# A change to a kernel

A Trainium2 kernel in Tile. Each change is traced through the code before it is run; then its result is given, and at the end why.

## The inputs

From the reference program:

~~~python
D_MODEL = 1024
BATCH = 1
SEQ = 1024
DEPTH = 1
CHUNK = 64
SUB = 16
N_SUB = CHUNK // SUB
EPS = 1e-6
A_HEADS = 8
A_DK = 128
A_KEY = A_HEADS * A_DK
A_DV = D_MODEL // A_HEADS
B_HEADS = 4
B_KEY = D_MODEL // 2
B_DK = B_KEY // B_HEADS
B_DV = D_MODEL // B_HEADS
B_RANK = 16
B_GATE_NORM = 16.0
C_HEADS = 8
C_DK = 128
C_KEY = C_HEADS * C_DK
C_DV = D_MODEL // C_HEADS
C_CONV = 4
C_QKV = 2 * C_KEY + D_MODEL
D_FF = 4 * D_MODEL
N_BRANCH = 3
SPLITS = (A_KEY, A_KEY, D_MODEL, D_MODEL,
          B_KEY, B_KEY, D_MODEL, B_RANK, D_MODEL,
          C_QKV, C_HEADS, C_HEADS, D_MODEL,
          N_BRANCH * D_MODEL)
N_IN = 2 * A_KEY + 2 * D_MODEL + 2 * B_KEY + 2 * D_MODEL + B_RANK + C_QKV + 2 * C_HEADS + D_MODEL + N_BRANCH * D_MODEL
_first_inputs = first_inputs
_narrow_inputs = first_inputs
D_MIX = D_MODEL
HEAD_DIM = 64
A_WIDTH = 3 * D_MIX // 8
A_HEADS_2 = A_WIDTH // HEAD_DIM
A_BLOCK = 128
B_WIDTH = 3 * D_MIX // 8
B_HEADS_2 = B_WIDTH // HEAD_DIM
def setup_inputs(seed=0):
    out = dict(first_inputs(seed))
    for name, value in second_inputs(seed + 1).items():
        if name != "x":
            out[name + "_2"] = value
    return out
def setup_inputs(seed=0):
    import zlib
    import numpy as np
    out = dict(_drawn_inputs(seed))
    spreads = {}
    factors = {'norm_mix_g_2': 8.0,
     'a_v_norm_g_2': 8.0,
     'a_spatial_w_2': 2.679,
     'a_spatial_b_2': 8.0,
     'b_conv_b_2': 8.0,
     'b_rg_w_2': 8.0,
     'b_rg_b_2': 64.0,
     'b_ig_w_2': 7.202,
     'b_ig_b_2': 64.0,
     'b_lambda_2': 4.785,
     'c_a_re_2': 64.0,
     'c_a_im_2': 39.048,
     'c_log_dt_2': 6.667,
     'c_b_re_2': 58.112,
     'c_b_im_2': 59.992,
     'c_c_re_2': 57.696,
     'c_c_im_2': 60.248,
     'c_glu_w_2': 7.092,
     'c_glu_b_2': 8.0,
     'mix_out_norm_g_2': 8.0,
     'norm_ffn_g_2': 8.0,
     'router_group_w_2': 4.708,
     'router_group_b_2': 8.0,
     'router_expert_w_2': 5.799,
     'router_expert_b_2': 64.0,
     'expert_w_gate_2': 4.708,
     'expert_w_up_2': 4.353,
     'expert_w_down_2': 4.366,
     'final_norm_g_2': 8.364}
    for name, (base, spread) in spreads.items():
        noise = np.random.default_rng([zlib.crc32(name.encode()), seed]).standard_normal(out[name].shape)
        drawn = base * np.exp(spread * noise) if base else spread * noise
        out[name] = jnp.asarray(drawn.astype(out[name].dtype))
    for name, factor in factors.items():
        out[name] = (out[name] * factor).astype(out[name].dtype)
    return out
~~~

## The kernel

This version passes the check below. Parts that the changes do not touch are left out, as marked.

~~~python
import math
from contextlib import ExitStack
import concourse.bass as bass
import concourse.tile as tile
from concourse import mybir
from concourse._compat import with_exitstack
import concourse._compat as _compat
def _quiet(msg, *args, **kwargs):
    pass
_compat.warn_once_per_call_stack = _quiet
_compat.log.warn_once_per_call_stack = _quiet
F32 = mybir.dt.float32
# ... lines 13 to 16 left out
OP = mybir.AluOpType
# ... lines 18 to 24 left out
T = 1024
D = 1024
NT = 8
EPS = 1e-6
PASSES = ((0, 0), (0, 1), (1, 0))
ORDER = [4 * g + j for j in range(4) for g in range(4)]
def bcast_rows(ap, n, parts=128):
    return bass.AP(tensor=ap.tensor, offset=ap.offset, ap=[[0, parts], [1, n]])
class Kern:
    PRI, PRC = 4000, 8000
    AHEAD = 6
    W_Q0, W_LV, W_S, W_FI, W_T, W_H, W_BI = 2.79, 2.35, 1.0, 4.5, 1.69, 1.6, 40.0
    W_FL, W_PC, W_R, W_FB, W_F0, W_D = 13.26, 16.93, 1.0, 21.76, 18.6, 5.0
    B_RAW, B_TE, LATE, B_RW, B_HL, ROUTE, EARLY = 2, 2, 2, 7, 10, 4, 6
    T_B, LEAD = 1, 3
    def __init__(s, ctx, tc, A, out, dbg):
        s.ctx, s.tc, s.nc, s.A, s.out, s.dbg = ctx, tc, tc.nc, A, out, dbg or {}
        s.clk = 0.0
        s.cst = ctx.enter_context(tc.tile_pool(name="cst", bufs=1))
# ... lines 44 to 51 left out
    def pool(s, name, side=None):
        return s.tc.tile_pool(name=name, bufs=1, side=side, reuse_waits="tile")
# ... lines 54 to 60 left out
    def psd(s):
        return s.pp.tile([128, 512], F32, name="pd", tag="pd", bufs=4)
    def psl(s):
        return s.pp.tile([128, 512], F32, name="pl", tag="pl", bufs=2)
    def pss(s):
        return s.pp.tile([128, 512], F32, name="ps", tag="ps", bufs=1)
    def pst(s):
        return s.pp.tile([128, 512], F32, name="pt", tag="pt", bufs=1)
    def consts(s):
        nc, cst = s.nc, s.cst
        with s.pool("cw") as w:
# ... lines 72 to 83 left out
            s.ident = cst.tile([128, 128], F32, name="ident")
# ... lines 85 to 105 left out
    def rsqrt(s, out, in_, scale, eps, n):
        nc = s.nc
        nc.vector.tensor_scalar(out, in_, scale, eps, op0=OP.mult, op1=OP.add)
        nc.gpsimd.tensor_tensor(out, out, s.mhalf[:, :n], op=OP.pow)
# ... lines 110 to 112 left out
    def piece(s, parts, k, at=None):
# ... lines 114 to 188 left out
    def drive(s, blocks, queues):
        cur, state = None, [None] * len(queues)
        while True:
            best, moved = None, False
            for n, q in enumerate(queues):
# ... lines 194 to 197 left out
                st = state[n]
# ... lines 199 to 240 left out
    def phase0(s, hT):
        nc, A = s.nc, s.A
# ... lines 243 to 255 left out
        for t in range(NT):
            nxt = norm(t + 1) if t < NT - 1 else None
# ... lines 258 to 264 left out
        nc, tc, A = s.nc, s.tc, s.A
# ... lines 266 to 285 left out
        free = s.free = dict(ic=4, ia=3, G=2, Gc=1, V=1)
# ... lines 287 to 289 left out
        on = s.on
# ... lines 291 to 379 left out
        nc, A, cst = s.nc, s.A, s.c1
# ... lines 381 to 407 left out
        s.on = {}
# ... lines 409 to 412 left out
    def small1(s, hT, w_in, QB):
        nc, A, cst, wk = s.nc, s.A, s.c1, s.wk
# ... lines 415 to 450 left out
        nc.scalar.activation(u, u, AF.Exp, scale=-1.0)
# ... lines 452 to 481 left out
        rw = s.wc.tile([64, 256], F32, name="rw", tag="oc", bufs=1)
# ... lines 483 to 487 left out
    def decay_b(s):
        nc, A, wk = s.nc, s.A, s.wk
# ... lines 490 to 493 left out
        for h in range(4):
# ... lines 495 to 497 left out
            for th in range(2):
# ... lines 499 to 501 left out
                mn.append(wk.tile([128, 512], F32, name="gmn", tag="tmp2", bufs=2))
# ... lines 503 to 554 left out
    def gla(s, qkf, key, j, vc, dv, gc, osc, first, flush):
        nc, wk, flag, free = s.nc, s.wk, s.flag, s.free
# ... lines 557 to 642 left out
        V = s.V
        S = None
        n = 512 // dv
        last = key == ("B", 3)
# ... lines 647 to 677 left out
        V = wk.tile([128, 8, 256], F32, name="V", tag="V", bufs=1)
# ... lines 679 to 736 left out
        nc.scalar.activation(acc, R, AF.Copy, scale=s.cw[:, 3, ci:ci + 1])
# ... lines 738 to 770 left out
    def prep_c(s, P):
# ... lines 772 to 778 left out
        be = s.wc.tile([128, 8, 128], F32, name="be", tag="be", bufs=1)
# ... lines 780 to 799 left out
        kT = s.wc.tile([128, T], F32, name="kT", tag="wc", bufs=3)
        for g in range(2):
            pt = s.pst()
            for c in range(4):
                s.tr(pt[:, c * 128:(c + 1) * 128], Kt[:, 4 * g + c], s.ident)
# ... lines 805 to 807 left out
        for dst, rhs in ((be, kT), (E, q)):
            for g in range(2):
                ps = s.pst()
                for c in range(4):
                    x = slice((4 * g + c) * 128, (4 * g + c + 1) * 128)
# ... lines 813 to 816 left out
            if dst is be:
                for b in range(4):
                    x = slice(32 * b, 32 * b + 32)
                    nc.scalar.dma_start(s.nb_d.rearrange("(c b) (j i) -> b j c i", b=4, i=32)[b], be[x, :, x])
        nc.vector.tensor_mul(q, q, br.rearrange("p c i -> p (c i)"))
        P.update(Kt=Kt, kT=kT, N=be, Q=E)
    def prep_v(s, P):
# ... lines 824 to 826 left out
        for g in range(2):
            pt = s.pst()
            for c in range(4):
                s.tr(pt[:, c * 128:(c + 1) * 128], v[:, (4 * g + c) * 128:(4 * g + c + 1) * 128], s.ident)
# ... lines 831 to 852 left out
    def inverse(s, P):
        nc, wk = s.nc, s.wk
        Y, N = s.Y, P["N"]
        for b in range(4):
            x = slice(32 * b, 32 * b + 32)
# ... lines 858 to 862 left out
        for g in range(2):
            pt = s.pst()
            for c in range(4):
                s.tr(pt[:, c * 128:(c + 1) * 128], Y[:, 4 * g + c], s.ident)
# ... lines 867 to 869 left out
        for a in (0, 64):
            b = a + 32
            xa, xb = slice(a, a + 32), slice(b, b + 32)
            ps = s.pst()
# ... lines 874 to 879 left out
            ps = s.pst()
# ... lines 881 to 886 left out
            if a == 0:
                ps = s.pst()
# ... lines 889 to 894 left out
        lo, up = slice(0, 64), slice(64, 128)
        ps = s.pst()
# ... lines 897 to 901 left out
        ps = s.pst()
# ... lines 903 to 907 left out
    def chain_c(s, P, flush):
# ... lines 909 to 926 left out
        for c in range(8):
            x = slice(c * 128, (c + 1) * 128)
            if c % 4 == 0:
                oc = s.wc.tile([128, 512], F32, name="oc", tag="oc", bufs=1)
            pb = s.pst()
# ... lines 932 to 948 left out
            mm(po, P["Q"][:, c], vn, stop=S is None)
# ... lines 950 to 971 left out
    def gain(s, pool, name):
        g = pool.tile([128, D], F32, name="gain", tag="gain", bufs=2)
        s.nc.scalar.dma_start(g, bcast_rows(s.A[name], D))
        return g
    def residual(s, pool, row, x_src, x_dst, gpost, gnext, hT, t, hr=2):
        nc = s.nc
        xt = pool.tile([128, D], F32, name="xr", tag="xr", bufs=2)
        nc.sync.dma_start(xt, x_src.rearrange("(t p) d -> t p d", p=128)[t])
        h = pool.tile([128, D], F32, name="hr", tag="hr", bufs=hr)
        st = pool.tile([128, 4], F32, name="st", tag="st", bufs=4)
        nc.scalar.activation(h, row, AF.Square, accum_out=st[:, 0:1])
        nc.vector.tensor_mul(row, row, gpost)
        s.rsqrt(st[:, 1:2], st[:, 0:1], 1.0 / D, EPS, 1)
        nc.vector.scalar_tensor_tensor(xt, row, st[:, 1:2], xt, op0=OP.mult, op1=OP.add)
        nc.sync.dma_start(x_dst.rearrange("(t p) d -> t p d", p=128)[t], xt)
        nc.scalar.activation(h, xt, AF.Square, accum_out=st[:, 2:3])
        s.rsqrt(st[:, 3:4], st[:, 2:3], 1.0 / D, EPS, 1)
        nc.vector.scalar_tensor_tensor(h, xt, st[:, 3:4], gnext, op0=OP.mult, op1=OP.mult)
        s.to_T(h, hT[t // 4], t % 4)
    def phase2(s, yT_d, x1_d):
        nc, tc, A = s.nc, s.tc, s.A
# ... lines 993 to 995 left out
        with s.pool("pw", "right") as pw, s.pool("p2") as pl:
            yT = s.yT
            W = []
            for k in range(8):
                for kw in {0: (0, 1, 2, 3), 4: (4, 5, 6, 7)}.get(k, ()):
                    W.append([s.piece([w[:, kw:kw + 1, nh * 512:(nh + 1) * 512]], 1,
                                      (pw, "wo", 13) if 2 * kw + nh < 13 else None) for nh in range(2)])
# ... lines 1003 to 1009 left out
            for t in range(8):
                o1 = pl.tile([128, D], F32, name="o1", tag="o1", bufs=3)
                ps = [s.psd(), s.psd()]
                for k in range(8):
                    for nh in range(2):
                        for i, (a, b) in enumerate(PASSES):
                            nc.tensor.matmul(ps[nh], yT[t // 4][:, a, k, (t % 4) * 128:(t % 4) * 128 + 128],
                                             W[k][nh][:, b, 0], start=(k == 0 and i == 0),
                                             stop=(k == 7 and i == 2))
                for nh in range(2):
                    nc.scalar.copy(o1[:, nh * 512:(nh + 1) * 512], ps[nh])
# ... lines 1021 to 1024 left out
    def phase3(s, hT, x1_d, x2_d):
        nc, tc, A = s.nc, s.tc, s.A
        up, down = A["w_up"][0], A["w_down"][0]
        dv = down.rearrange("(f p) n -> p f n", p=128)
        hN = [None, None]
        with s.pool("p3", "right") as pl, s.pool("p3a") as pa:
            ups = {}
            def expand(fb, at=(None,) * 4):
                U = ups[fb] = {}
                def ev(n, th, ps):
                    if th == 0:
                        U[n] = pl.tile([128, 2, T], F32R, name="uT", tag="uT", bufs=s.LATE * 2)
                    x = slice(th * 512, (th + 1) * 512)
# ... lines 1038 to 1043 left out
            def contract(fbs, P, t, nh):
                ps = s.psd()
# ... lines 1046 to 1052 left out
                o = acc[:, t, nh * 512:(nh + 1) * 512]
# ... lines 1054 to 1058 left out
            def rows(fb, nh, at=None):
                return [s.piece([dv[:, 2 * fb + k:2 * fb + k + 1, nh * 512:(nh + 1) * 512]], 1, at)
# ... lines 1061 to 1064 left out
            acc = pa.tile([128, 8, D], F32, name="acc")
            for fb in range(16 - s.LATE):
                if fb > 1:
                    s.dense_ch(hT, *expand(fb))
                for nh in range(2):
                    P = rows(fb, nh)
                    for t in range(8):
                        contract([fb], [P], t, nh)
# ... lines 1073 to 1078 left out
            with s.pool("p3b") as pb:
                gp = s.gain(pb, "ln_mlp_post")
                gn = s.gain(pb, "norm_mix_g_2")
                P = [[rows(fb, nh, (pb, "wd", 4 * s.LATE - 2) if nh == 0 or fb < 15 else None)
                      for fb in late] for nh in range(2)]
                for t in range(8):
                    for nh in range(2):
                        contract(late, P[nh], t, nh)
# ... lines 1087 to 1098 left out
    def s5_tables(s, pl):
        nc, A, cst = s.nc, s.A, s.cst
        V = nc.vector
# ... lines 1102 to 1107 left out
        pt = s.pst()
        for i in range(3):
            nc.tensor.transpose(pt[:, i * 8:(i + 1) * 8], src[:, i].rearrange("q g p -> q (g p)"),
                                s.ident[:8, :8])
        k = pl.tile([128, 20, 8], F32, name="s5k")
        V.tensor_copy(k[:, 0:3], pt[:, :24].rearrange("p (a q) -> p a q", a=3))
        are, aim, dt = k[:, 0], k[:, 1], k[:, 2]
# ... lines 1115 to 1118 left out
        V.tensor_scalar(t, th, 0.15915494309189535, None, op0=OP.mult)
        V.tensor_scalar(t, t, 12582912.0, None, op0=OP.add)
        V.tensor_scalar(t, t, 12582912.0, None, op0=OP.subtract)
# ... lines 1122 to 1125 left out
        nc.scalar.activation(sh, th, AF.Sin, scale=0.5)
        nc.scalar.activation(em, ex, AF.Tanh, scale=0.5)
        nc.scalar.activation(t, ex, AF.Exp)
        V.scalar_tensor_tensor(em, t, 1.0, em, op0=OP.add, op1=OP.mult)
        s.r8 = cst.tile([128, 8], F32, name="r8")
        nc.scalar.activation(s.r8, ex, AF.Exp, scale=8.0)
        V.tensor_mul(c1, sh, sh)
        V.tensor_scalar(c1, c1, -2.0, None, op0=OP.mult)
        P = pl.tile([128, 2, 9, 8], F32, name="s5P")
        re1, im1 = k[:, 14], k[:, 15]
        V.scalar_tensor_tensor(re1, c1, 1.0, em, op0=OP.add, op1=OP.mult)
        V.tensor_add(re1, re1, c1)
        V.scalar_tensor_tensor(im1, em, 1.0, sn, op0=OP.add, op1=OP.mult)
# ... lines 1139 to 1155 left out
        for n in (1, 2, 4):
            lo, hi = slice(1, n + 1), slice(n + 1, 2 * n + 1)
# ... lines 1158 to 1160 left out
        B = pl.tile([128, 4, 8, 16], F32, name="s5B")
# ... lines 1162 to 1173 left out
        pt = s.pst()
        for i in range(2):
            nc.tensor.transpose(pt[:, i * 128:(i + 1) * 128], Cn[:, i].rearrange("p g m -> p (g m)"),
                                s.ident)
# ... lines 1178 to 1195 left out
        for i in range(2):
            for g in range(2):
                pt = s.pst()
                for q in range(4):
                    nc.tensor.transpose(pt[:, q * 128:(q + 1) * 128],
                                        W[:, i, 4 * g + q].rearrange("p t c -> p (t c)"), s.ident)
# ... lines 1202 to 1205 left out
        for g4 in range(4):
            ps = s.psl()
            for gi in range(4):
                g = g4 * 4 + gi
                gg, q = divmod(g, 8)
                x = slice(gg * 64, gg * 64 + 64)
# ... lines 1212 to 1247 left out
    def phase4(s, hT, x2_d, x3_d, hn_d, next_pools):
        nc, tc, A = s.nc, s.tc, s.A
        pl = s.p4
        w = A["w_in_2"][0]
        GELU = AF.Gelu_apprx_tanh
        def t4(name):
            return pl.tile([128, T], F32, name=name, tag="q4", bufs=17)
# ... lines 1255 to 1277 left out
        nc.scalar.activation(z[:, 0], z[:, 0], AF.Exp, scale=-1.0)
# ... lines 1279 to 1300 left out
        def ev_b(base):
            def ev(n, th, ps):
                i = base + n
                x = slice(th * 512, (th + 1) * 512)
# ... lines 1305 to 1319 left out
        hs.append(s.rglru(pl, t4, bx[2], 2, cw, cb, rgb, igb, m4, gw))
        s.dense_ch(hT, s.wcols(w, (1280, 256)), ev_b(4))
        for m in range(3):
            nc.vector.tensor_mul(hs[m], hs[m], bg[m])
            yB.append(hs[m])
        yC = fin_c(dcol, glb)
        uv = {}
        def ev_a(base):
            def ev(n, th, ps):
                i = base + n
# ... lines 1330 to 1336 left out
        for g in range(2):
            pt = s.pst()
            for h in range(3):
                nc.tensor.transpose(pt[:, h * 128:(h + 1) * 128], ws[:, 3 * g + h], s.ident)
# ... lines 1341 to 1349 left out
        nc.scalar.dma_start(gv, bcast_rows(A["a_v_norm_g_2"], 384))
# ... lines 1351 to 1354 left out
        for b in range(8):
            pt = s.pst()
            for m in range(3):
                nc.tensor.transpose(pt[:, m * 128:(m + 1) * 128], uv[m][:, b * 128:(b + 1) * 128], s.ident)
            sq = pl.tile([128, 512], F32, name="vsq", tag="q2", bufs=3)
            nc.scalar.activation(sq[:, :384], pt[:, :384], AF.Square, accum_out=sv[:, b, 0:1])
            s.rsqrt(sv[:, b, 1:2], sv[:, b, 0:1], 1.0 / 384, EPS, 1)
# ... lines 1362 to 1366 left out
        for m in range(3):
            u = uv[3 + m]
            for g in range(2):
                ps = s.psl()
# ... lines 1371 to 1380 left out
            yA.append(u)
        s.project(t4, e9, yA, yB, yC, x2_d, x3_d, hn_d, next_pools)
    def rglru(s, pl, t4, x, m, cw, cb, rgb, igb, m4, gw):
        nc = s.nc
        c1 = slice(m, m + 1)
        xc = t4("xc")
        nc.vector.tensor_scalar(xc, x, cw[:, 3, c1], cb[:, 0, c1], op0=OP.mult, op1=OP.add)
        for i in range(1, 4):
            nc.vector.scalar_tensor_tensor(xc[:, i:], x[:, :T - i], cw[:, 3 - i, c1], xc[:, i:],
                                           op0=OP.mult, op1=OP.add)
        a, b = t4("lra"), t4("lrb")
        for th in range(2):
            xx = slice(th * 512, (th + 1) * 512)
            pr = s.psl()
            nc.tensor.matmul(pr, gw[:, 0, m], xc[:, xx], start=True, stop=True)
            pi = s.psl()
            nc.tensor.matmul(pi, gw[:, 1, m], xc[:, xx], start=True, stop=True)
            t = pl.tile([128, 512], F32, name="lrt", tag="q2", bufs=3)
            nc.scalar.activation(t, pr, AF.Tanh, scale=0.5, bias=rgb[:, 0, c1])
            ti = pl.tile([128, 512], F32, name="lri", tag="q2", bufs=3)
            nc.scalar.activation(ti, pi, AF.Tanh, scale=0.5, bias=igb[:, 0, c1])
            nc.vector.scalar_tensor_tensor(b[:, xx], ti, 1.0, xc[:, xx], op0=OP.add, op1=OP.mult)
            nc.scalar.activation(ti, t, AF.Tanh, scale=m4[:, c1], bias=m4[:, c1])
            nc.scalar.activation(a[:, xx], t, AF.Exp, scale=m4[:, c1], bias=m4[:, c1])
            nc.vector.tensor_mul(t, a[:, xx], a[:, xx])
            nc.vector.scalar_tensor_tensor(t, t, 1.0, ti, op0=OP.add, op1=OP.mult)
            nc.scalar.activation(t, t, AF.Sqrt, scale=-0.25)
# ... lines 1408 to 1410 left out
    def s5_front(s, pl, t4, e, cx):
        nc = s.nc
        V = nc.vector
# ... lines 1414 to 1421 left out
        for st in range(8):
            nc.scalar.dma_start(X[(7 - st) * 16:(8 - st) * 16], src[st])
# ... lines 1424 to 1430 left out
        for i in range(2):
            for g4 in range(2):
                ps = s.psl()
# ... lines 1434 to 1451 left out
        V.tensor_tensor_scan(U[0], Rf, a, 0.0, op0=OP.mult, op1=OP.add)
        V.tensor_tensor_scan(U[1], Rf, b, 0.0, op0=OP.mult, op1=OP.add)
        S = []
        for i in range(2):
            o = (a, b)[i]
            ov = o.rearrange("p (q n) -> p q n", q=8)
            z0, z1 = (Z[0], Z[1]) if i == 0 else (Z[1], Z[0])
            v3 = lambda x: x.rearrange("p (q n) -> p q n", q=8)[:, :, :127]
            nc.gpsimd.memset(ov[:, :, 0:1], 0.0)
            V.tensor_mul(v3(t), v3(z1), v3(U[1]))
            V.tensor_mul(ov[:, :, 1:], v3(z0), v3(U[0]))
            V.tensor_tensor(ov[:, :, 1:], ov[:, :, 1:], v3(t), op=OP.subtract if i == 0 else OP.add)
            S.append(ov)
        def back(dcol, glb):
# ... lines 1466 to 1469 left out
            for st in range(8):
                nc.scalar.dma_start(Tt[(7 - st) * 16:(8 - st) * 16, :, st * 16:],
                                    s.k_d[:, :, :(8 - st) * 16])
            y_d = s.dr.tile([8, 16, 16, 128], F32, name="s5y_d")
            for g4 in range(4):
                ps = s.psl()
                for gi in range(4):
# ... lines 1477 to 1479 left out
                    x = slice(gg * 64, gg * 64 + 64)
# ... lines 1481 to 1491 left out
            for g in range(2):
# ... lines 1493 to 1501 left out
                yg.append(yc)
            out = []
            for n in range(2):
                y = t4("s5out")
                yv = y.rearrange("p (n s) -> p s n", s=8)
                for th in range(2):
                    xx = slice(th * 512, (th + 1) * 512)
                    ps = s.psl()
# ... lines 1510 to 1513 left out
                    nc.scalar.activation(tt, ps, AF.Tanh, scale=0.5, bias=glb[:, 0, n:n + 1])
# ... lines 1515 to 1518 left out
                out.append(y)
            return out
        yield back
    def project(s, t4, e9, yA, yB, yC, x2_d, x3_d, hn_d, next_pools):
        nc, tc, A, pl = s.nc, s.tc, s.A, s.p4
        V = nc.vector
# ... lines 1525 to 1533 left out
        nc.scalar.dma_start(rb[:, 0:4], bcast_rows(A["router_group_b_2"], 4))
        nc.scalar.dma_start(rb[:, 4:20], bcast_rows(A["router_expert_b_2"], 16))
# ... lines 1536 to 1540 left out
        V.tensor_reduce(fold, s.ident.rearrange("p (j c) -> p c j", j=4)[:, :20], axis=AX.X, op=OP.add)
# ... lines 1542 to 1546 left out
        def normed(Y, k0, scale, mul):
            acc = t4("ysq")
            for i, y in enumerate(Y):
                q = t4("ysq") if i else acc
                nc.scalar.activation(q, y, AF.Square)
                if i:
                    nc.gpsimd.tensor_add(acc, acc, q)
            ps = s.pss()
# ... lines 1555 to 1558 left out
            s.rsqrt(r, ps[:, :8], scale, EPS, 8)
            if mul != 1.0:
                V.tensor_scalar(r, r, mul, None, op0=OP.mult)
            for k, y in enumerate(Y, k0):
                for th in range(2):
                    x = slice(th * 512, (th + 1) * 512)
                    hi = yT[th][:, 0, k]
                    nc.scalar.activation(hi, y[:, x], AF.Copy, scale=g[:, k:k + 1])
                    V.scalar_tensor_tensor(yT[th][:, 1, k], y[:, x], g[:, k:k + 1], hi.bitcast(F32),
                                           op0=OP.mult, op1=OP.subtract)
# ... lines 1569 to 1574 left out
        def partial(ks, r):
            for cb in range(4):
                x = slice(cb * 256, (cb + 1) * 256)
                acc = [s.psd() for _ in range(4)]
                for kk in (ks[:2], ks[2:]):
                    if not kk:
                        continue
# ... lines 1582 to 1593 left out
        for t in range(8):
            o1.append(t4("o1"))
# ... lines 1596 to 1601 left out
        for k in range(3):
            for nh in range(2):
                raw = s.wp.tile([128, 512], F32, name="wr", tag="wr", bufs=2)
                nc.sync.dma_start(raw, w[:, k, nh * 512:(nh + 1) * 512])
                s.split(PA[k][:, nh], raw, 512)
        gn = t4("gn")
        nc.scalar.dma_start(gn, bcast_rows(A["norm_ffn_g_2"], D))
        s.route_consts()
        H = {}
        def norm(t):
            with tc.high_priority(s.PRI):
                x = o1[t]
                nc.sync.dma_start(x3_d.rearrange("(t p) d -> t p d", p=128)[t], x)
                ss = pl.tile([128, 1], F32, name="st", bufs=3)
                h = t4("hr")
                nc.scalar.activation(h, x, AF.Square, accum_out=ss)
                s.rsqrt(rn[:, t:t + 1], ss, 1.0 / D, EPS, 1)
                V.scalar_tensor_tensor(h, x, rn[:, t:t + 1], gn, op0=OP.mult, op1=OP.mult)
                nc.sync.dma_start(hn_d.rearrange("(t p) d -> t p d", p=128)[t], h)
        def turn(t):
            with tc.high_priority(s.PRI):
                x, hT = o1[t], t4("hnT").rearrange("p (k t) -> p k t", k=8)
                for gg in range(2):
                    pt = s.psl()
                    for k in range(4):
                        nc.tensor.transpose(pt[:, k * 128:(k + 1) * 128],
                                            x[:, (4 * gg + k) * 128:(4 * gg + k + 1) * 128], s.ident)
                    nc.scalar.copy(hT[:, 4 * gg:4 * gg + 4], pt.rearrange("p (k t) -> p k t", k=4))
            H[t] = hT
        L = {}
        def logits(t):
            with tc.high_priority(s.PRI):
                ps = s.psd()
# ... lines 1635 to 1640 left out
        def logits_sum(t):
            with tc.high_priority(s.PRI):
                ps = s.psd()
# ... lines 1644 to 1659 left out
        with tc.manual_schedule(engines={PE}):
            for t in range(10):
                if t < 8:
                    x = o1[t]
                    for nh in range(2):
                        ps = s.psd()
                        for k in range(3):
                            for i, (a, b) in enumerate(PASSES):
                                nc.tensor.matmul(ps, lhs(t, a, k), PA[k][:, nh, b],
                                                 start=(k == 0 and i == 0), stop=(k == 2 and i == 2))
                        add(x[:, nh * 512:(nh + 1) * 512], ps, rA, t)
                        if nh == 0 and t >= 2:
# ... lines 1672 to 1677 left out
                if 1 <= t <= 8:
                    turn(t - 1)
# ... lines 1680 to 1685 left out
    def route_consts(s):
        nc, mo = s.nc, s.mo
        def iota(name, n, pattern, base, mul):
            t = mo.tile([128, n], F32, name=name)
            nc.gpsimd.iota(t, pattern=pattern, base=base, channel_multiplier=mul,
                           allow_small_or_imprecise_dtypes=True)
            return t
        s.iof = iota("iof", 128, [[1, 128]], 0, 0)
        s.tokf = iota("tokf", 16, [[1024, 2], [128, 8]], 1, 1).rearrange("p (i t) -> p i t", i=2)
# ... lines 1695 to 1697 left out
    def route(s, lg, lo, hi, tl):
        nc, tc = s.nc, s.tc
        V = nc.vector
# ... lines 1701 to 1705 left out
        def first_max(x, mx, oh):
# ... lines 1707 to 1710 left out
            V.tensor_tensor(oh, i4, sc1[:, :, None].to_broadcast([128, n, 4]), op=OP.is_equal)
# ... lines 1712 to 1718 left out
        V.tensor_reduce(gw, ge, axis=AX.X, op=OP.add)
# ... lines 1720 to 1742 left out
        ps = s.pss()
# ... lines 1744 to 1746 left out
        if hi == 8:
            nc.tensor.matmul(ps[:, 128:144], s.ones, C[:, n], start=True, stop=True,
                             skip_group_check=True)
            s.cnt = s.mo.tile([128, 17], I32, name="cnt")
            V.tensor_copy(s.cnt[:, :16], ps[:, 128:144])
            mx = tl("cmx", 1)
            V.tensor_reduce(mx, ps[:, 128:144], axis=AX.X, op=OP.max)
            V.tensor_copy(s.cnt[:, 16:17], mx)
# ... lines 1755 to 1772 left out
        if lo == 0:
            s.table = s.pst()
        tb, rows = s.table[:, :128], []
        for i in range(2):
            HP = tl("HP", n, 128)
            HQ = tl("HQ", n, 128)
            rows.append(HP)
            for t in range(n):
                o = i * n + t
                (nc.gpsimd if o % 2 else V).tensor_scalar(HP[:, t], s.iof, dc[:, 0, o:o + 1], None,
                                                          op0=OP.is_equal)
                V.tensor_scalar(HQ[:, t], s.iof, dc[:, 1, o:o + 1], s.tokf[:, i, lo + t:lo + t + 1],
                                op0=OP.is_equal, op1=OP.mult)
# ... lines 1786 to 1788 left out
            s.slots = s.mo.tile([128, 128], I32, name="slots")
# ... lines 1790 to 1793 left out
        V.tensor_scalar(m1, p, 1.0, None, op0=OP.add)
# ... lines 1795 to 1797 left out
        for i in range(2):
            HG = tl("HG", n, 128)
            for t in range(n):
                nc.gpsimd.tensor_scalar(HG[:, t], s.iof, dc[:, 1, i * n + t:i * n + t + 1],
                                        s.gate[:, i, lo + t:lo + t + 1], op0=OP.is_equal, op1=OP.mult)
                nc.tensor.matmul(s.table[:, 128:256], rows[i][:, t], HG[:, t], start=False,
                                 stop=(hi == 8 and i == 1 and t == n - 1), skip_group_check=True)
        if hi == 8:
            s.gslot = s.mo.tile([128, 128], F32, name="gslot")
            nc.scalar.copy(s.gslot, s.table[:, 128:256])
    def half(s, e, f, r, after=None):
        rows = lambda name: s.A[name][0][e].rearrange("(k p) n -> p k n", p=128)
        t = s.rw.tile([128, 4, 512], F32, name="half", tag="rw", bufs=s.B_RW)
# ... lines 1811 to 1821 left out
    def load(s, n, after=None):
        while len(s.halves) < min(n, 96):
            u, r = divmod(len(s.halves), 2)
            s.halves.append(s.half(ORDER[u // 3], u % 3, r, after))
    def moe(s, hn_d, x3_d):
        nc, tc, A = s.nc, s.tc, s.A
        V = nc.vector
        NB = 3
        with s.pool("me") as pl:
            ia = pl.tile([128, 128], I32, name="ia")
            ifull = pl.tile([128, 128], I32, name="ifull")
            for v, m in ((ifull, T - 1), (ia, 3 * T - 1)):
                V.tensor_single_scalar(v, s.slots, m, op=OP.bitwise_and)
            XG = [pl.tile([128, D], F32, name=f"xg{b}") for b in range(NB)]
            XT = [pl.tile([128, 2, 8, 128], F32R, name=f"xT{b}") for b in range(NB)]
            EH = [pl.tile([128, 2, 4, 128], F32R, name=f"ehT{b}") for b in range(NB)]
            ET = [pl.tile([128, 256], F32, name=f"et{b}") for b in range(NB)]
            YO = [pl.tile([128, D], F32, name=f"yo{b}") for b in range(2)]
            W = []
            BANKS = [s.psd() for _ in range(4)] + [s.pss(), s.pst()]
            def fetch(e, b, full=False, to=None):
                o = 8 * e + b
                nc.gpsimd.indirect_dma_start(
                    out=XG[b if to is None else to], out_offset=None, in_=hn_d,
                    in_offset=bass.IndirectOffsetOnAxis(ap=(ifull if full else ia)[:, o:o + 1], axis=0),
                    **({} if full else dict(bounds_check=T - 1, oob_is_err=False)))
            def turn(b, gs=(0, 1)):
                x, xT = XG[b], XT[b]
                for g in gs:
                    pt = s.psl()
                    for k in range(4):
                        nc.tensor.transpose(pt[:, k * 128:(k + 1) * 128],
                                            x[:, (4 * g + k) * 128:(4 * g + k + 1) * 128], s.ident)
                    pv = pt.rearrange("p (k t) -> p k t", k=4)
                    hi = xT[:, 0, 4 * g:4 * g + 4]
                    nc.scalar.copy(hi, pv)
                    V.tensor_sub(xT[:, 1, 4 * g:4 * g + 4], pv, hi.bitcast(F32))
            def split_of(x):
                w = pl.tile([128, 2, 2, 512], F32R, name="hl", tag="hl", bufs=s.B_HL)
                nc.scalar.copy(w[:, 0], x)
                V.tensor_sub(w[:, 1], x, w[:, 0].bitcast(F32))
                return w
            def step():
                n = len(W)
                if n < 192:
                    W.append(split_of(s.halves[n // 2][:, n % 2 * 2:n % 2 * 2 + 2]))
            def products(ps, lhs, w, i, first, last):
                for n, (a, c) in enumerate(PASSES):
                    nc.tensor.matmul(ps, lhs[:, a], w[i // 2][:, c, i % 2], start=first and n == 0,
                                     stop=last and n == 2)
            def gate_up(b, w, f, step=lambda: None):
                ps = BANKS[f] if b == 0 else BANKS[3 + b]
                for k in range(8):
                    if k % 2 == 0:
                        step()
                    products(ps, XT[b][:, :, k], w, k, k == 0, k == 7)
                    if f == 1 and k == s.LEAD:
                        turned(b, 0)
                g, x, t = ps[:, :256], ps[:, 256:], ET[b]
                nc.scalar.activation(t, g, AF.Tanh, scale=0.5)
                V.scalar_tensor_tensor(t, t, 1.0, g, op0=OP.add, op1=OP.mult)
                V.scalar_tensor_tensor(t, t, 0.5, x, op0=OP.mult, op1=OP.mult)
            def turned(b, f):
                pt = s.psl()
                pv = pt[:, :256].rearrange("p (k t) -> p k t", k=2)
                for k in range(2):
                    nc.tensor.transpose(pv[:, k], ET[b][:, k * 128:(k + 1) * 128], s.ident)
# ... lines 1889 to 1895 stand in the diff
                    if n % 2 == 0:
                        step()
                    products(Q[nh], EH[b][:, :, k], w, 2 * k + nh, k == 0, k == 3)
                    if n == s.T_B:
# ... lines 1900 to 1907 stand in the diff
                    out=x3_d, out_offset=bass.IndirectOffsetOnAxis(ap=ia[:, o:o + 1], axis=0),
                    in_=yo, in_offset=None, bounds_check=T - 1, oob_is_err=False, compute_op=OP.add)
            def more(c, fn):
                with tc.If(c > 128):
                    fn(1)
                    with tc.If(c > 256):
                        fn(2)
            def rest(q, b, c):
                if b == 8:
# ... lines 1917 to 1934 stand in the diff
                    fetch(ORDER[0], b, True)
                s.load(s.B_RW, XG[0])
                turn(0)
                c = count(0)
# ... lines 1939 to 1944 stand in the diff
                    for f in range(3):
                        u = 3 * q + f
                        if f == 0 and q < 15:
                            for b in range(NB):
                                fetch(ORDER[q + 1], b)
# ... lines 1950 to 1957 stand in the diff
                            if f == 0 and q < 15:
                                c1 = count(q + 1)
                        else:
                            if q < 15:
# ... lines 1962 to 1991 stand in the diff
        x1_d, x2_d, x3_d, hn_d = (dt(n, T, D) for n in ("x1_d", "x2_d", "x3_d", "hn_d"))
        with ExitStack() as ds:
            s.c1 = ds.enter_context(s.pool("c1"))
            s.consts()
            s.wp = ds.enter_context(s.pool("wp"))
            s.hp = ds.enter_context(s.pool("hp"))
            yT_d = s.phase1()
            s.second(ds, yT_d, x1_d, x2_d, x3_d, hn_d)
    def second(s, ds, yT_d, x1_d, x2_d, x3_d, hn_d):
        with ExitStack() as es:
            s.mo = es.enter_context(s.pool("mo", "right"))
            hT = s.phase2(yT_d, x1_d)
            hT = s.phase3(hT, x1_d, x2_d)
            s.halves = []
            s.x3v = x3_d.rearrange("(t p) d -> p t d", p=128)
            def next_pools():
                ds.close()
                s.rw = es.enter_context(s.pool("rwa"))
                s.load(s.EARLY)
# ... lines 2011 to 2017 stand in the diff
    "w_up", "w_down", "norm_mix_g_2", "w_in_2", "a_v_norm_g_2", "a_spatial_w_2", "a_spatial_b_2",
    "b_conv_w_2", "b_conv_b_2", "b_rg_w_2", "b_rg_b_2", "b_ig_w_2", "b_ig_b_2", "b_lambda_2", "c_a_re_2",
    "c_a_im_2", "c_log_dt_2", "c_b_re_2", "c_b_im_2", "c_c_re_2", "c_c_im_2", "c_d_2", "c_glu_w_2",
    "c_glu_b_2", "mix_out_norm_g_2", "w_out_2", "norm_ffn_g_2", "router_group_w_2", "router_group_b_2",
    "router_expert_w_2", "router_expert_b_2", "expert_w_gate_2", "expert_w_up_2", "expert_w_down_2",
    "final_norm_g_2",
]
def kernel(**inputs):
    import numpy as _np
    import concourse.bacc as _bacc
    from concourse.bass_utils import run_bass_kernel_spmd as _run
    nc = _bacc.Bacc("TRN2", target_bir_lowering=False, num_devices=1)
    arrays, args = {}, {}
    for name in _INS:
        a = _np.ascontiguousarray(inputs[name])
        arrays[f"in_{name}_dram"] = a
        args[name] = nc.dram_tensor(f"in_{name}_dram", a.shape, mybir.dt.from_np(a.dtype),
                                    kind="ExternalInput").ap()
    out = nc.dram_tensor("out_0_dram", (1, T, D), F32, kind="ExternalOutput").ap()
    with tile.TileContext(nc, schedule_with_timeline_sim=True) as tc:
        with ExitStack() as ctx:
            Kern(ctx, tc, args, out[0], None).main()
    r = _run(nc, [arrays], core_ids=[0])
    return r.results[0]["out_0_dram"]
~~~

## The check

Each version is built for the chip and then run in the instruction-level simulator with its race detector on. The run must end, and the outputs must be finite and agree with the reference within bounds. A version can fail by a data race, a semaphore race, a deadlock, NaN or inf, wrong values, a read of memory that it has not written, or a refusal by the build. The simulator fills memory that was never written with NaN and refuses most reads of bytes that still belong to an earlier tile. Tile gives a tile its slot at its first write; tiles of one tag take their slots in the order in which the code first writes them, while other ready work may be reordered; a deadlock over slots is found when the kernel is built.

## Change 1, to the kernel above

~~~diff
--- before.py
+++ after.py
@@ -1889,7 +1889,7 @@
                 hi = EH[b][:, 0, 2 * f:2 * f + 2]
                 nc.scalar.copy(hi, pv)
                 V.tensor_sub(EH[b][:, 1, 2 * f:2 * f + 2], pv, hi.bitcast(F32))
-            def down(b, w, e, o, step=lambda: None, between=()):
+            def down(b, w, e, o, step=lambda: None, between=(), tail=()):
                 Q = BANKS[2:4] if b == 0 else BANKS[4:6]
                 between = list(between)
                 for n, (k, nh) in enumerate(((0, 0), (1, 0), (0, 1), (1, 1), (2, 0), (3, 0), (2, 1), (3, 1))):
@@ -1900,8 +1900,11 @@
                         turned(b, 1)
                     if n > s.LEAD and between:
                         between.pop(0)()
+                o += 8 * e
+                if tail:
+                    tail[0](Q, o)
+                    return
                 yo = YO[b % 2]
-                o += 8 * e
                 nc.scalar.activation(yo[:, :512], Q[0], AF.Copy, scale=s.gslot[:, o:o + 1])
                 V.tensor_scalar(yo[:, 512:], Q[1], s.gslot[:, o:o + 1], None, op0=OP.mult)
                 nc.gpsimd.indirect_dma_start(
@@ -1917,18 +1920,102 @@
                     return
                 with tc.If(c > 128 * b):
                     e = ORDER[q]
-                    fetch(e, b, to=0)
-                    turn(0)
+                    fetch(e, b, to=1)
+                    turn(1)
                     for f in range(3):
                         w = []
                         for r in range(2):
                             x = s.half(e, f, r)
                             w += [split_of(x[:, 2 * i:2 * i + 2]) for i in range(2)]
                         if f < 2:
-                            gate_up(0, w, f)
+                            gate_up(1, w, f)
                         else:
-                            down(0, w, e, b)
+                            down(1, w, e, b)
                     rest(q, b + 1, c)
+            def others():
+                with tc.If(most > 128 * NB):
+                    for q in range(16):
+                        rest(q, NB, count(q))
+                s.gf = s.rw.tile([128, 2, D], F32, name="half", tag="rw", bufs=s.B_RW)[:, 0]
+                nc.sync.dma_start(s.gf, bcast_rows(A["final_norm_g_2"], D))
+                s.x3 = []
+                for i in range(4):
+                    s.x3.append(s.rw.tile([128, 2, D], F32, name="half", tag="rw", bufs=s.B_RW))
+                    for t in range(2):
+                        nc.sync.dma_start(s.x3[i][:, t], s.x3v[:, 2 * i + t])
+                o = 8 * ORDER[15]
+                st = pl.tile([128, 1], F32, name="st0")
+                V.tensor_copy(st, ia[:, o:o + 1])
+                alltok = XG[1]
+                nc.gpsimd.iota(alltok, pattern=[[1, T]], base=0, channel_multiplier=0,
+                               allow_small_or_imprecise_dtypes=True)
+                sel = pl.tile([128, 2, 2, 512], F32R, name="hl", tag="hl", bufs=s.B_HL)
+                s.sel = sel[:, 0].rearrange("p a n -> p (a n)")
+                V.tensor_scalar(s.sel, alltok, st, None, op0=OP.is_equal)
+            def final(Q, o):
+                ov = s.out.rearrange("(t p) d -> t p d", p=128)
+                xs = [s.x3[t // 2][:, t % 2] for t in range(8)]
+                y = pl.tile([128, 2, 2, 512], F32R, name="hl", tag="hl", bufs=s.B_HL)
+                P = [None] * 8
+                banks = lambda t: ((s.psl(), s.psl()), (s.pss(), s.pst()), (s.psd(), s.psd()),
+                                   (s.psd(), s.psd()))[t % 4]
+                AHEAD, PRE = (0, 1, 4, 6), 2
+                def old(t):
+                    P[t] = banks(t)
+                    if t in AHEAD:
+                        for nh in range(2):
+                            nc.tensor.matmul(P[t][nh], s.ident, xs[t][:, nh * 512:(nh + 1) * 512],
+                                             start=True, stop=False)
+                for t in range(PRE):
+                    old(t)
+                g = s.gslot[:, o:o + 1]
+                for nh in range(2):
+                    nc.scalar.activation(y[:, 0, nh], Q[nh], AF.Copy, scale=g)
+                    V.scalar_tensor_tensor(y[:, 1, nh], Q[nh], g, y[:, 0, nh].bitcast(F32),
+                                           op0=OP.mult, op1=OP.subtract)
+                st = [pl.tile([128, 4], F32, name=f"st{t}") for t in range(8)]
+                q = [XG[2]] * 8
+                def sums(t):
+                    for nh in range(2):
+                        for a in range(2):
+                            nc.tensor.matmul(P[t][nh], s.sel[:, t * 128:(t + 1) * 128], y[:, a, nh],
+                                             start=t not in AHEAD and a == 0, stop=a == 1)
+                def squares(t):
+                    z = st[t]
+                    if t in AHEAD:
+                        for nh in range(2):
+                            nc.scalar.activation(q[t][:, nh * 512:(nh + 1) * 512], P[t][nh], AF.Square,
+                                                 accum_out=z[:, nh:nh + 1])
+                    else:
+                        for nh in range(2):
+                            x = xs[t][:, nh * 512:(nh + 1) * 512]
+                            V.tensor_add(x, x, P[t][nh])
+                        nc.scalar.activation(q[t], xs[t], AF.Square, accum_out=z[:, 0:1])
+                def scale(t):
+                    z, x = st[t], xs[t]
+                    if t in AHEAD:
+                        V.tensor_add(z[:, 0:1], z[:, 0:1], z[:, 1:2])
+                    s.rsqrt(z[:, 2:3], z[:, 0:1], 1.0 / D, EPS, 1)
+                    return z, x
+                def out(t):
+                    z, x = st[t], xs[t]
+                    if t in AHEAD:
+                        for nh in range(2):
+                            c = slice(nh * 512, (nh + 1) * 512)
+                            V.scalar_tensor_tensor(x[:, c], P[t][nh], z[:, 2:3], s.gf[:, c],
+                                                   op0=OP.mult, op1=OP.mult)
+                    else:
+                        V.scalar_tensor_tensor(x, x, z[:, 2:3], s.gf, op0=OP.mult, op1=OP.mult)
+                    nc.sync.dma_start(ov[t], x)
+                for t in range(8):
+                    if t >= PRE:
+                        old(t)
+                    sums(t)
+                    squares(t)
+                    if t:
+                        out(t - 1)
+                    scale(t)
+                out(7)
             count = lambda q: nc.values_load(s.cnt[0:1, ORDER[q]:ORDER[q] + 1], min_val=0, max_val=1024)
             with tc.manual_schedule(engines={POOL, PE, ACT, DVE}):
                 for b in range(NB):
@@ -1939,6 +2026,7 @@
                 more(c, turn)
                 for n in range(s.B_HL - 4):
                     step()
+                most = nc.values_load(s.cnt[0:1, 16:17], min_val=0, max_val=1024)
                 for q in range(16):
                     e = ORDER[q]
                     nxt = [lambda: turn(0, (0,)), lambda: turn(0, (1,))] if q < 15 else ()
@@ -1950,8 +2038,13 @@
                         w = W[4 * u:4 * u + 4]
                         if f < 2:
                             gate_up(0, w, f, step)
+                        elif q < 15:
+                            down(0, w, e, 0, step, nxt)
                         else:
-                            down(0, w, e, 0, step, nxt)
+                            more(c, lambda b: down(b, w, e, b))
+                            others()
+                            down(0, w, e, 0, tail=(final,))
+                            continue
                         s.load(2 * u + s.B_HL // 2 + s.B_RW)
                         if f < 2:
                             more(c, lambda b: gate_up(b, w, f))
@@ -1962,30 +2055,6 @@
                                 more(c1, turn)
                             more(c, lambda b: down(b, w, e, b))
                     c = c1
-                most = nc.values_load(s.cnt[0:1, 16:17], min_val=0, max_val=1024)
-                with tc.If(most > 128 * NB):
-                    for q in range(16):
-                        rest(q, NB, count(q))
-                s.gf = s.rw.tile([128, 2, D], F32, name="half", tag="rw", bufs=s.B_RW)[:, 0]
-                nc.sync.dma_start(s.gf, bcast_rows(A["final_norm_g_2"], D))
-                s.x3 = []
-                for i in range(4):
-                    s.x3.append(s.rw.tile([128, 2, D], F32, name="half", tag="rw", bufs=s.B_RW))
-                    for t in range(2):
-                        nc.sync.dma_start(s.x3[i][:, t], s.x3v[:, 2 * i + t])
-    def last(s):
-        nc = s.nc
-        V = nc.vector
-        with s.pool("p7") as pl:
-            ov = s.out.rearrange("(t p) d -> t p d", p=128)
-            for t in range(8):
-                x = s.x3[t // 2][:, t % 2]
-                q = pl.tile([128, D], F32, name="sq7", bufs=2)
-                st = pl.tile([128, 2], F32, name="st7", bufs=4)
-                nc.scalar.activation(q, x, AF.Square, accum_out=st[:, 0:1])
-                s.rsqrt(st[:, 1:2], st[:, 0:1], 1.0 / D, EPS, 1)
-                V.scalar_tensor_tensor(x, x, st[:, 1:2], s.gf, op0=OP.mult, op1=OP.mult)
-                nc.scalar.dma_start(ov[t], x)
     def main(s):
         nc, tc = s.nc, s.tc
         dt = lambda n, *sh: s.dr.tile(list(sh), F32, name=n)
@@ -2011,7 +2080,6 @@
             with s.pool("p4e", "right") as s.p4e, s.pool("p4", "right") as s.p4:
                 s.phase4(hT, x2_d, x3_d, hn_d, next_pools)
             s.moe(hn_d, x3_d)
-            s.last()
 _INS = [
     "x", "ln_mix_pre", "ln_mix_post", "ln_mlp_pre", "ln_mlp_post", "w_in", "hgrn_lb_logits", "gla_w_gk",
     "gla_b_gk", "gdn_conv", "gdn_a_log", "gdn_dt_bias", "hgrn_onorm", "gla_onorm", "gdn_onorm", "w_out",
~~~

### Trace

1. The diff, in order.
   - `down` gains `tail`; `o += 8 * e` moves up, and a tail returns before `YO` and the scatter-add.
   - `rest` moves from buffers 0 to 1: XG, XT, EH, ET, banks 4 and 5, `YO[b % 2]`.
   - `others` holds the old epilogue (rest blocks, `gf` and `x3` under tag `half`), plus `st0`, an iota in XG[1], and `sel` under tag `hl`.
   - `final` adds the last expert's block to x3 by matmul, normalises it and stores it. It uses tags pl, ps, pt, pd, hl and st0..st7, and XG[2] as scratch.
   - `most` is loaded before the loop.
   - For q=15, f=2 the order becomes `more`, `others`, `down(0, tail)`, `continue`.
   - `last` and pool `p7` go.

2. `down` without a tail. `o` now becomes 8e+b before `yo`, and both readers, `s.gslot[:, o:o + 1]` and `ia[:, o:o + 1]`, come later. Ordinary calls compute the same thing.

3. Does the `continue` skip needed work? Before unit u, W holds min(192, 6+4u) splits: 6 at u=0, 102 at u=24, 192 at u=47. W[188:192] therefore exists without further steps. The skipped `s.load` would stop at 96, since unit 46 asks for 92+5+7. `more(c, down)` is called explicitly beforehand, and `nxt` is () at q=15. Nothing is lost.

4. Why buffer 1 in `rest`, and is it free? The pending `down(0)` needs EH[0][:, :, 0:2] from f=0 and ET[0] from f=1, which `turned(b, 1)` transposes. `rest` now touches XG[1], XT[1], EH[1] and ET[1], whose earlier uses, up to `more`'s `down(1)`, are already issued. `gate_up(1)` takes `BANKS[3 + b]`, which is bank 4, for both f; its second group waits for the reads of the first. `down(1)` takes BANKS[4:6]. ET[0] and EH[0] are untouched. Rows of XG[1] skipped by the bounds check are not unwritten, because `fetch(ORDER[0], b, True)` filled every buffer.

5. Tag `hl` has 10 slots. During `others`, W[188:192] hold 4 and 6 remain. One f of `rest` takes 4. The next f finds two free and waits for two from the previous f, whose PE reads precede it, with its tanh also earlier on ACT. No cycle arises, since slots come from a free pool. After the If, `sel` and `y` make 4+2=6.

6. Tag `half` has 7 slots. `gf` and four x3 tiles take 5, each [128,2,1024] fp32 = 8 KiB, the same as [128,4,512]. Every half was already read by a split by u=47, so all can be released.

7. Are the x3 loads complete without the last block? `nc.sync.dma_start(s.x3[i][:, t], s.x3v[:, 2 * i + t])` follows all scatters: q<15, then the `more` blocks of q=15, then the rest blocks. x3_d is a DRAM tile, so read-after-write is tracked. Only (e=15, b=0) is missing, and the matmul supplies it; it is neither counted twice nor omitted.

8. Selection. ORDER[15] = 4·3+3 = 15, so `others` reads column 120, as does `final` with o=0+8·15. `ia` is masked with 3071 = 2048+1023. Valid slots give 0..1023; a slot marked by the 2048 bit never equals an iota value, just as the scatter's bounds check drops it. The line building slot values is left out, but the scatter relied on the same marking. `sel[slot, token]` as lhsT contracts over slots, and `s.sel[:, t * 128:(t + 1) * 128]` gives token tile t, matching `(t p) d`. Values in unused rows of y must be finite: XG[0] was fully fetched first, so stale rows are finite.

9. Written-before-read. `sel[:, 0]` is fully written, 1024 columns. y[:, 0, nh] and y[:, 1, nh] are both written for nh=0,1 before `sums`. The fp32r tiles are written as F32R by ACT and DVE, as the passing splits are. Each DVE instruction has at most one PSUM tensor: Q with SBUF hi, x with P, P with gf. GpSimd's compute touches XG[1], z and `s.mhalf`, all in SBUF. No operand breaks the PSUM rules in the Trainium skill's page on PSUM.

10. Does `banks` exhaust PSUM? The lambda calls tile() eight times per call and keeps two. A slot is given at first write, so the six discarded tiles never take one.

11. PSUM slots by hand.
    - t=0: two pl slots, free after `turned(0, 1)`'s ACT and DVE reads.
    - t=1: ps and pt, from BANKS[4], BANKS[5], last used in `others`.
    - t=2: two pd slots; BANKS[0], BANKS[1] ended with the gate_up calls.
    - t=3: two pd slots, Q's own, whose y reads come before the t loop.
    - t=4: pl again; `out(0)` was issued in trip 1.
    - t=5: P[1] was consumed by `squares(1)`.
    - t=6: P[2] was consumed by `squares(2)`.
    - t=7: P[3] was consumed by `squares(3)`.

    Each release precedes its claimant in the manual order of PE, ACT, DVE and POOL, so no cycle is found.

12. Accumulation flags. For t in (0,1,4,6), wait: AHEAD is (0, 1, 4, 6), so t=1 also takes the identity path, and step 11's t=5 entry needs correcting. P[1] is then written by `old(1)` before y and read last by `out(1)`, issued in trip 2; t=5 claims ps/pt three trips later, so it still closes. P[6] is read last by `out(6)` in trip 7. For these t, `start=True` on the fp32 identity opens the bank, and the two sel products use start=False, last stop=True. Other t start at a=0. Each group has its own bank, so no first_mm clears another's bits.

13. Tag clash: `name="st0"` [128,1] and `f"st{t}"` with t=0 [128,4] may share one slot. The first is last read by the DVE `is_equal`. The second is first written by `squares(0)` on ACT, which needs y and sums(0), which reads sel. The release comes first, so there is no deadlock or stale byte.

14. Normalisation order. For t=0, ACT squares both halves into z[:,0:1] and z[:,1:2], DVE adds them, and rsqrt writes z[:,2:3] on DVE then POOL; `out(0)` follows in trip 1. For t=2, `V.tensor_add` updates x, and one Square fills z[:,0:1]. t=7 ends with `out(7)`. XG[2] is only a write target, on ACT. AHEAD rows overwrite x after the identity matmul read it; Tile orders that. Each ACT read and DVE read of one bank is serialised by Tile.

15. `most` earlier: `s.cnt[0:1, 16:17]` is written in `route`, before moe. SBUF growth is eight tiny slots, since the two `st0` share one, and the total cannot be formed.

16. Weighing. The riskiest new access is the reuse of Q's banks and ps/pt in `final`; it closes because the y reads precede `sums(3)` and `others` precedes `old(1)`. Residual doubt sits in slot allocation around the conditional and in mixing fp32 with fp32r in one group. The forecast is that it passes.

Verdict before the run: it passes the check (chance of passing: 79 in 100).

### Result

The version deadlocked.

~~~text
DeadlockException: Deadlock detected!
Tile hl_33184 (needed by I-33148, BassTileConditionalBlock from kernel.py::1936) is waiting for a slot of tag 'hl' (without tag= or offset=, a tile's tag is its name) of pool 'me' (bufs=10); only 4 of that tag's slots are held (by hl_32897, hl_32906, hl_32974, hl_32983), but this control-flow block can't start until as many are free as its body uses.
If the tiles on a line above must be live at the same time, raise bufs= for their tag or give some of them another tag.
  line 2105, in kernel: with tile.TileContext(nc, schedule_with_timeline_sim=True) as tc:
~~~

## Trying a fix

The message says that the block at line 1936, `with tc.If(most > 128 * NB):`, wants free at entry every `hl` slot its body uses; 4 of 10 are held. Those four are W[188:192], still to be read by `down(0, w, e, 0, tail=(final,))`, because the change puts `others()` before it. The body's `split_of` calls tile() anew: 4 per f, 12 per `rest` block, so over many blocks it uses all 10, and 6 are free. The old order ran this If after the last `down`. Step 5 counted slots passing on inside the body, not the demand at entry. One repair is to cap that demand at 6. Four tiles made once per `others` and rewritten by each f ask for 4 and add no SBUF; a new tag would add 32 KiB. No `half` tile is pending there.

~~~diff
--- before.py
+++ after.py
@@ -1857,6 +1857,7 @@
                     nc.scalar.copy(hi, pv)
                     V.tensor_sub(xT[:, 1, 4 * g:4 * g + 4], pv, hi.bitcast(F32))
-            def split_of(x):
-                w = pl.tile([128, 2, 2, 512], F32R, name="hl", tag="hl", bufs=s.B_HL)
+            def split_of(x, w=None):
+                if w is None:
+                    w = pl.tile([128, 2, 2, 512], F32R, name="hl", tag="hl", bufs=s.B_HL)
                 nc.scalar.copy(w[:, 0], x)
                 V.tensor_sub(w[:, 1], x, w[:, 0].bitcast(F32))
@@ -1916,5 +1917,5 @@
                     with tc.If(c > 256):
                         fn(2)
-            def rest(q, b, c):
+            def rest(q, b, c, R):
                 if b == 8:
                     return
@@ -1927,14 +1928,15 @@
                         for r in range(2):
                             x = s.half(e, f, r)
-                            w += [split_of(x[:, 2 * i:2 * i + 2]) for i in range(2)]
+                            w += [split_of(x[:, 2 * i:2 * i + 2], R[2 * r + i]) for i in range(2)]
                         if f < 2:
                             gate_up(1, w, f)
                         else:
                             down(1, w, e, b)
-                    rest(q, b + 1, c)
+                    rest(q, b + 1, c, R)
             def others():
+                R = [pl.tile([128, 2, 2, 512], F32R, name="hl", tag="hl", bufs=s.B_HL) for _ in range(4)]
                 with tc.If(most > 128 * NB):
                     for q in range(16):
-                        rest(q, NB, count(q))
+                        rest(q, NB, count(q), R)
                 s.gf = s.rw.tile([128, 2, D], F32, name="half", tag="rw", bufs=s.B_RW)[:, 0]
                 nc.sync.dma_start(s.gf, bcast_rows(A["final_norm_g_2"], D))
~~~

The block now asks for 4 `hl` slots with 6 free. Even if the four stay held, W[188:192], `sel` and `y` bring the count to exactly 10. Each f's splits wait for the previous f's matmuls, which precede them in program order, so no cycle arises. XT[1] and EH[1] are likewise made outside and first written under an If. What remains is a hidden fault in `final`, chiefly its PSUM slots or the repeated tag `st0`. Chance of passing: 77 in 100.

The patched version passed the check.

The run confirms that four reusable tiles let the block start, and that the doubts the forecast named in `final`, its PSUM slots and `st0`, caused no failure in the check; the patched version was not run on a chip. The patch cures the fault. Each of the four tiles is rewritten by the next f, which adds no real wait in the order written: the next f's copies on ACT already stand behind a `Tanh` that needs every matmul reading the four tiles, or, after f = 2, behind the copies of the next `turn(1)`, whose transposes follow those matmuls on PE. The result shown does not say whether `most` exceeded 384, so it is not known whether the check ran the body of that If.

## Why change 1 failed

The deciding rule comes from the message: a conditional block reserves its slots at entry, for the whole body, so those that pass on inside it do not help it start. Before change 1 this If stood after the loop, when every `down` that reads `W` had been issued, and no slot it needed depended on an instruction written behind it.

On a chip. The build stops while the instructions are being ordered, so no program exists and nothing reaches a chip.

The trace in hindsight. Step 5 failed. It counted "`W[188:192]` hold 4 and 6 remain" correctly, then closed with "the next f finds two free and waits for two from the previous f". That treats the If body as flat code taking slots one tile at a time. It was never asked whether a conditional block may claim slots piecemeal.

Step 16 named "slot allocation around the conditional" as residual doubt without testing it. Steps 1 and 6 also call the tag of `gf` and `x3` `half`; that is the tiles' name, and the tag is `rw`, a slip that did not cause the failure. The release argument in step 11 was corrected for t = 1 in step 12 and is not what failed; the patched version keeps those lines and passes.

To carry over. When a change leaves a Tile control-flow block ahead of code that still reads tiles written before it, count for each tag whose tiles the body first writes the slots held across the block, and compare what is left with the number of slots that the whole body uses, which is at most `bufs`.
